# A change to a kernel

A Trainium2 kernel in raw Bass. Each change is traced through the code before it is run; then its result is given, and at the end why.

## The inputs

From the reference program:

~~~python
D_MODEL = 1024
BATCH = 1
SEQ = 512
DEPTH = 1
MIX_WIDTH = D_MODEL
RET_HEADS = 4
RET_DK = MIX_WIDTH // (2 * RET_HEADS)
RET_DV = MIX_WIDTH // (2 * RET_HEADS)
RET_WIDTH = RET_HEADS * RET_DV
RET_CHUNK = 128
DIFF_HEADS = 4
DIFF_DQK = MIX_WIDTH // (4 * DIFF_HEADS)
DIFF_DV = 2 * DIFF_DQK
DIFF_WIDTH = DIFF_HEADS * DIFF_DV
Q_BLOCK = 128
IN_SPLITS = [RET_HEADS * RET_DK, RET_HEADS * RET_DK, RET_WIDTH, RET_WIDTH,
             DIFF_HEADS * 2 * DIFF_DQK, DIFF_HEADS * 2 * DIFF_DQK, DIFF_WIDTH]
IN_COLS = sum(IN_SPLITS)
IN_OFFSETS = [int(o) for o in np.cumsum(IN_SPLITS)[:-1]]
PEER_HEADS = 8
PEER_TOPK = 16
N_KEYS = 128
N_EXPERTS = N_KEYS * N_KEYS
PEER_DQ = 256
PEER_TOKEN_BLOCK = 128
RMS_EPS = 1e-6
NEG_INF = -1e30
CHUNK = 64
EPS = 1e-6
N_HEADS_A = 8
N_KV_A = 2
HEAD_DIM = 64
ROT_DIM = HEAD_DIM // 4
ROPE_THETA = 500000.0
N_IDX_HEADS = 8
IDX_DIM = 32
IDX_ROT_DIM = IDX_DIM // 4
TOPK_MAX = 256
WIDTH_A = N_HEADS_A * HEAD_DIM
N_POOL_GROUPS = 4
def setup_inputs(seed=0):
    out = dict(first_inputs(seed))
    for name, value in second_inputs(seed + 1).items():
        if name != "x":
            out[name + "_2"] = value
    return out
def setup_inputs(seed=0):
    import zlib
    import numpy as np
    out = dict(_drawn_inputs(seed))
    spreads = {}
    factors = {'diff_lambda': 6.481,
     'diff_subln_g': 3.642,
     'norm_ffn_g': 3.312,
     'norm_g_2': 5.734,
     'merge_bias_2': 8.0,
     'q_norm_g_2': 8.0,
     'k_norm_g_2': 8.0}
    for name, (base, spread) in spreads.items():
        noise = np.random.default_rng([zlib.crc32(name.encode()), seed]).standard_normal(out[name].shape)
        drawn = base * np.exp(spread * noise) if base else spread * noise
        out[name] = __import__('jax').numpy.asarray(drawn.astype(out[name].dtype))
    for name, factor in factors.items():
        out[name] = (out[name] * factor).astype(out[name].dtype)
    return out
~~~

## The kernel

This version passes the check below. Parts that the changes do not touch are left out, as marked.

~~~python
from concourse import mybir
import concourse.bass as bass
import numpy as np
F32 = mybir.dt.float32
F32R = mybir.dt.float32r
F16 = mybir.dt.float16
I32 = mybir.dt.int32
U32 = mybir.dt.uint32
ALU = mybir.AluOpType
ACT = mybir.ActivationFunctionType
AX_X = mybir.AxisListType.X
P = 128
T = 512
D = 1024
TT = T // P
KT = D // P
BANK = 512
# ... lines 18 to 22 left out
PEER_HEADS, PEER_TOPK, N_KEYS = 8, 16, 128
HK = PEER_HEADS * PEER_TOPK
HP = PEER_HEADS * 2
A_HEADS, KV_HEADS, HEAD_DIM = 8, 2, 64
IDX_HEADS, IDX_DIM = 8, 32
# ... lines 28 to 30 left out
class Lane:
    def __init__(self, engine, own):
        self.engine = engine
# ... lines 34 to 37 left out
    def wait_ge(self, semaphore, value):
        if self.passed.get(semaphore.num, 0) < value:
            self.engine.wait_ge(semaphore, value)
            self.passed[semaphore.num] = value
    def step(self, instruction):
        instruction.then_inc(self.own, 1)
        self.steps += 1
        return self.steps
    def settle(self, n=None):
        self.wait_ge(self.own, self.steps if n is None else n)
class Region:
    def __init__(self, nc, start):
        self.nc, self.at = nc, start
    def tensor(self, name, shape, dtype):
        size = int(np.prod(shape[1:])) * mybir.dt.size(dtype)
        made = self.nc.alloc_sbuf_tensor_at(name, list(shape), dtype, offset=self.at)
        self.at += (size + 63) // 64 * 64
        return made
def semaphores(nc, names):
    return [nc.alloc_semaphore(name) for name in names.split()]
class Signals:
    def __init__(self, nc):
        self.tensor_step, self.scalar_step, self.vector_step, self.pool_step = semaphores(
            nc, "tensor_step scalar_step vector_step pool_step")
        self.tables_arrived, self.lambda_arrived, self.subln_arrived, self.alibi_arrived, self.decay_arrived = semaphores(
            nc, "tables_arrived lambda_arrived subln_arrived alibi_arrived decay_arrived")
        self.x_arrived = semaphores(nc, "x_arrived0 x_arrived1 x_arrived2 x_arrived3")
        self.weights_arrived = semaphores(nc, "weights_arrived0 weights_arrived1 weights_arrived2")
        self.weights_high, self.weights_low, self.multiplied = semaphores(nc, "weights_high weights_low multiplied")
        (self.norm_squared_act, self.norm_squared_dve, self.norm_mean, self.norm_root, self.norm_scale,
         self.scales_spread, self.turned, self.turned_high, self.turned_low) = semaphores(
            nc, "norm_squared_act norm_squared_dve norm_mean norm_root norm_scale scales_spread turned turned_high turned_low")
        self.evicted_act, self.evicted_dve = semaphores(nc, "evicted_act evicted_dve")
        (self.lambda_summed, self.lambda_powered, self.diff_scored, self.diff_biased,
         self.diff_powered, self.diff_softmaxed, self.diff_turned, self.diff_copied, self.diff_multiplied,
         self.diff_head_out) = semaphores(
            nc, "lambda_summed lambda_powered diff_scored diff_biased diff_powered diff_softmaxed "
                "diff_turned diff_copied diff_multiplied diff_head_out")
        (self.ret_scored, self.ret_weighted, self.ret_multiplied, self.ret_head_out, self.diff_squared,
         self.ret_squared, self.head_scaled, self.x_added) = semaphores(
            nc, "ret_scored ret_weighted ret_multiplied ret_head_out diff_squared ret_squared head_scaled x_added")
        (self.subkeys_arrived, self.query_act, self.query_dve, self.keys_scored, self.scores_act, self.scores_dve,
         self.gate_shifted, self.gate_powered, self.picked) = semaphores(
            nc, "subkeys_arrived query_act query_dve keys_scored scores_act scores_dve gate_shifted gate_powered picked")
        self.gates_cleared, self.gates_placed = semaphores(nc, "gates_cleared gates_placed")
        self.gates_added = semaphores(nc, " ".join(f"gates_added{i}" for i in range(ADDED)))
        self.picked_turned, self.picked_moved, self.hot_parts, self.gates_built, self.gates_moved, self.gates_stored = semaphores(
            nc, "picked_turned picked_moved hot_parts gates_built gates_moved gates_stored")
        self.u_arrived = semaphores(nc, "u_arrived0 u_arrived1 u_arrived2 u_arrived3")
        self.u_high, self.u_low, self.hidden_summed, self.hidden_out = semaphores(
            nc, "u_high u_low hidden_summed hidden_out")
        self.hidden_stored = semaphores(nc, "hidden_stored0 hidden_stored1 hidden_stored2")
        self.gate_arrived = semaphores(nc, "gate_arrived0 gate_arrived1")
        self.hidden_arrived = semaphores(nc, "hidden_arrived0 hidden_arrived1")
        self.v_arrived = semaphores(nc, "v_arrived0 v_arrived1")
        self.v_high, self.v_low, self.gated, self.gated_high, self.gated_low, self.v_multiplied, self.v_added = semaphores(
            nc, "v_high v_low gated gated_high gated_low v_multiplied v_added")
        self.places_ready, self.row_weighed, self.rows_added = semaphores(nc, "places_ready row_weighed rows_added")
        self.units_arrived = semaphores(nc, "units_arrived0 units_arrived1")
        self.rows_arrived = semaphores(nc, " ".join(f"rows_arrived{i}" for i in range(ROWS)))
# ... lines 98 to 105 stand in the diff
        (self.a_scored, self.a_biased, self.a_negated, self.a_powered, self.a_turned, self.a_copied,
         self.a_multiplied, self.a_head_out, self.attended) = semaphores(
            nc, "a_scored a_biased a_negated a_powered a_turned a_copied a_multiplied a_head_out attended")
        self.pooled, self.mixed_summed, self.mixed = semaphores(nc, "pooled mixed_summed mixed")
        (self.b_high, self.b_low, self.a_high_turned, self.a_high, self.a_low, self.gate_moved, self.gate_opened,
         self.branch_b, self.branch_a, self.combined, self.y_high, self.y_low, self.out_added, self.out_stored) = semaphores(
            nc, "b_high b_low a_high_turned a_high a_low gate_moved gate_opened branch_b branch_a combined y_high y_low "
                "out_added out_stored")
class Group:
    def __init__(self, chunk, chunks, rows, width, token_major, n_banks):
        self.chunk, self.chunks, self.rows, self.width = chunk, chunks, rows, width
        self.token_major, self.n_banks = token_major, n_banks
        self.tiles = chunks * rows
        self.end = chunk + chunks
class WeightStream:
    ROWS, RAW, PAIRS = 2, 3, 3
    BYTES = ROWS * BANK * 4 * (RAW + 2 * PAIRS)
    def __init__(self, region):
        shape = [P, self.ROWS * BANK]
        self.raw = [region.tensor(f"weights_raw{i}", shape, F32) for i in range(self.RAW)]
        self.high = [region.tensor(f"weights_high{i}", shape, F32R) for i in range(self.PAIRS)]
        self.low = [region.tensor(f"weights_low{i}", shape, F32R) for i in range(self.PAIRS)]
        self.chunks = []
        self.multiplied_after = []
        self.groups = {}
    def add(self, name, weights, columns, token_major, n_banks=4, first_row=0):
# ... lines 132 to 137 stand in the diff
            before = self.multiplied_after[-1] if self.chunks else 0
            self.chunks.append((view[:, k:k + rows, :], rows, width))
            self.multiplied_after.append(before + n_banks)
    def part(self, buffer, n):
        _, rows, width = self.chunks[n]
        return buffer[:, 0:rows * width].rearrange("p (k c) -> p k c", k=rows)
    def summed(self, name, i):
        g = self.groups[name]
        return self.multiplied_after[g.end - 1] - g.n_banks + i + 1
class Machine:
# ... lines 148 to 155 left out
        self.bank = [nc.alloc_psum_tensor(f"bank{i}", [P, BANK], F32) for i in range(8)]
        self.bank_freed = [None] * 8
    def await_bank(self, b):
        if self.bank_freed[b] is not None:
            self.pe.wait_ge(*self.bank_freed[b])
# ... lines 161 to 193 left out
        self.ident = region.tensor("ident", [P, P], F32)
# ... lines 195 to 203 left out
        self.stream = WeightStream(Region(nc, self.stream_at))
# ... lines 205 to 209 left out
def split_weights_scalar(m, last):
    st, act, s = m.stream, m.act, m.s
    while act.split <= min(last, m.open - 1):
        n = act.split
        act.wait_ge(s.weights_arrived[n % st.RAW], 16 * (n // st.RAW + 1))
        if n >= st.PAIRS:
            act.wait_ge(s.multiplied, st.multiplied_after[n - st.PAIRS])
        act.engine.activation(st.part(st.high[n % st.PAIRS], n), st.part(st.raw[n % st.RAW], n), ACT.Copy).then_inc(s.weights_high, 1)
# ... lines 218 to 228 left out
    engine.matmul(out, lh, rh, start=first, stop=False)
    engine.matmul(out, lh, rl, start=False, stop=False)
    return engine.matmul(out, ll, rh, start=False, stop=last)
def project_tensor(m, name, data, data_ready, banks, freed, between=None):
    st, pe, s = m.stream, m.pe, m.s
    g = st.groups[name]
    high, low = data
    for c in range(g.chunk, g.end):
        weight_high, weight_low = st.part(st.high[c % st.PAIRS], c), st.part(st.low[c % st.PAIRS], c)
        pe.wait_ge(s.weights_low, c + 1)
        for i, b in enumerate(banks):
            if c == g.chunk:
                m.await_bank(b)
            for r in range(g.rows):
                k = (c - g.chunk) * g.rows + r
                if i == 0:
                    pe.wait_ge(*data_ready(k))
                part = slice(i * P, i * P + P if g.token_major else min(i * P + P, g.width))
                if g.token_major:
                    left = (high[:, k, part], low[:, k, part])
                    right = (weight_high[:, r, 0:g.width], weight_low[:, r, 0:g.width])
                    out = m.bank[b][:, 0:g.width]
                else:
                    left = (weight_high[:, r, part], weight_low[:, r, part])
                    right = (high[:, k, :], low[:, k, :])
                    out = m.bank[b][0:part.stop - part.start, :]
                done = three_products(pe.engine, out, left, right, k == 0, k == g.tiles - 1)
            done.then_inc(s.multiplied, 1)
            if between is not None:
                between()
    for i, b in enumerate(banks):
        m.bank_freed[b] = freed(i)
def project_scalar(m, name, between=None, evict=None):
    g = m.stream.groups[name]
    for c in range(g.chunk, g.end):
        split_weights_scalar(m, c + 2)
        for i in range(g.n_banks):
            if evict is not None and c == g.end - 1:
                evict(i)
            if between is not None:
                between()
def project_vector(m, name, between=None, evict=None):
    g = m.stream.groups[name]
    for c in range(g.chunk, g.end):
        split_weights_vector(m, c + 2)
        for i in range(g.n_banks):
            if evict is not None and c == g.end - 1:
                evict(i)
            if between is not None:
                between()
# ... lines 279 to 287 left out
def spread_scales(m, keep, spread, scale, tiles):
    for t in tiles:
        m.dve.engine.tensor_scalar(spread[:, t, :], keep.ident[:, :], scale[:, t:t + 1], None, ALU.mult).then_inc(m.s.scales_spread, 1)
def turn_scaled(m, keep, spread, tiles_before, turned_before):
    pe, s = m.pe, m.s
    for pair in (0, 2):
        for k in range(KT):
            if pair == 0:
                m.await_bank(k)
# ... lines 297 to 303 left out
NORM_X, NORM_DIFF, NORM_RET, NORM_FFN, NORM_LAST, NORM_RESIDUAL, NORM_KV, NORM_Q = (1, 2), 3, 4, (5, 6), (7, 8, 9), 10, 11, 12
LAST_TILES = (slice(0, 1), slice(1, 3), slice(3, 4))
# ... lines 306 to 331 left out
        self.nothing = region.tensor("nothing", [P, CLEARED], F32)
# ... lines 333 to 363 left out
    rows = m.dram["x"].rearrange("(t p) d -> p t d", p=P)
# ... lines 365 to 370 left out
def mixing_tensor(m, keep, b):
    pe, s = m.pe, m.s
    ident = keep.ident[:, :]
    pe.wait_ge(s.tables_arrived, 80)
    turn_scaled(m, keep, b.spread, 0, 0)
    def gather(name, banks, between=None):
        project_tensor(m, name, (b.h_high, b.h_low), lambda k: (s.turned_low, k + 1), banks,
                       lambda i: evicted(m, name, i), between)
# ... lines 379 to 382 left out
    def score(i):
# ... lines 384 to 387 left out
        m.await_bank(4)
        m.await_bank(5)
# ... lines 390 to 394 left out
    def weigh(i):
        h, t = DIFF_ITEMS[i]
        pe.wait_ge(s.diff_softmaxed, i + 1)
        m.await_bank(6)
# ... lines 399 to 401 left out
        m.bank_freed[6] = (s.diff_copied, i + 1)
    def multiply(i):
# ... lines 404 to 407 left out
        if t == 0:
            m.await_bank(7)
# ... lines 410 to 433 left out
    def retention():
        for h in range(RET_HEADS):
            for j in range(TT):
                n = (TT - j) * P
                m.await_bank(4 + j % 2)
# ... lines 439 to 446 left out
            m.await_bank(out)
# ... lines 448 to 461 left out
    def turn_mix(k, bank, rows):
        m.await_bank(bank)
# ... lines 464 to 467 left out
        m.bank_freed[bank] = (s.turned_low, KT + k + 1)
# ... lines 469 to 480 left out
def mixing_scalar(m, keep, b):
    act, s, dram = m.act, m.s, m.dram
    x = keep.x
    rows = dram["x"].rearrange("(t p) d -> p t d", p=P)
    for t in (1, 3):
        act.engine.dma_start(x[:, t, :], rows[:, t, :]).then_inc(s.x_arrived[t], 16)
    act.engine.dma_start(keep.ident[:, :], dram["identity"]).then_inc(s.tables_arrived, 16)
# ... lines 488 to 505 left out
    for k in range(KT):
        act.wait_ge(s.turned, k + 1)
        act.engine.activation(b.h_high[:, k, :], m.bank[k][:, :], ACT.Copy, scale=keep.gains[0][:, k:k + 1]).then_inc(s.turned_high, 1)
    act.engine.dma_start(keep.alibi[:, :], dram["alibi"]).then_inc(s.alibi_arrived, 16)
    act.engine.dma_start(keep.decay[:, :], dram["decay"]).then_inc(s.decay_arrived, 16)
    def evict(name, i, out, source, func=ACT.Copy, scale=1.0):
        act.wait_ge(s.multiplied, m.stream.summed(name, i))
        act.engine.activation(out, source, func, scale=scale).then_inc(s.evicted_act, 1)
# ... lines 514 to 537 left out
    def attention():
        for i in range(len(DIFF_ITEMS) + 4):
# ... lines 540 to 548 left out
            if 0 <= i - 4 < len(DIFF_ITEMS) and DIFF_ITEMS[i - 4][1] == TT - 1:
                h = DIFF_ITEMS[i - 4][0]
                act.wait_ge(s.diff_multiplied, i - 4 + 1)
                act.engine.activation(b.mix[:, :, h * P:h * P + P], m.bank[7][:, :].rearrange("p (t v) -> p t v", t=TT),
                                      ACT.Copy).then_inc(s.diff_head_out, 1)
                heads_out.append(h)
            if 0 <= i - 3 < len(DIFF_ITEMS):
# ... lines 556 to 560 left out
                act.engine.activation(b.turned_weights[w % 2][:, 0:n], m.bank[6][:, 0:n], ACT.Copy).then_inc(s.diff_copied, 1)
# ... lines 562 to 578 left out
    def retention():
        for h in range(RET_HEADS):
# ... lines 581 to 584 left out
            act.engine.activation(b.mix[:, :, BANK + h * P:BANK + h * P + P], m.bank[out][:, :].rearrange("p (t v) -> p t v", t=TT),
                                  ACT.Copy).then_inc(s.ret_head_out, 1)
# ... lines 587 to 594 left out
    def split_mix(k, bank):
        act.wait_ge(s.turned, KT + k + 1)
        act.engine.activation(b.mix_high[:, k, :], m.bank[bank][:, :], ACT.Copy).then_inc(s.turned_high, 1)
    act.wait_ge(s.multiplied, m.stream.summed("ret_gate", 3))
# ... lines 599 to 618 left out
def mixing_vector(m, keep, b):
# ... lines 620 to 645 left out
    def evict(name, i, out, source):
        dve.wait_ge(s.multiplied, m.stream.summed(name, i))
# ... lines 648 to 781 left out
ROWS, UNITS = 8, 8
ADDED, BUILT = 2, 2
TA = ADDED * P
HOT = 16
BLOCKS = P // HOT
BATCH = 4
TWO = 2
# ... lines 789 to 843 left out
        rows = [P, HOT // TWO, N_KEYS, TWO]
# ... lines 845 to 948 left out
def choose_tensor(m, keep, p):
    pe, s = m.pe, m.s
    yield
    for t in range(TT):
        for n in range(CHOICE_STEPS + 6):
            if t == BUILT + 1 and n == 3:
                b = GATE_BANKS[0]
                pe.wait_ge(s.picked, t)
                m.await_bank(b)
# ... lines 958 to 962 left out
def choose_scalar(m, keep, p):
    act, s = m.act, m.s
    yield
    for t in range(TT):
        for n in range(CHOICE_STEPS + 6):
# ... lines 968 to 970 left out
            if t == BUILT + 1 and n == 5:
                act.wait_ge(s.picked_turned, 1)
                for i in range(3):
                    act.engine.activation(p.chosen[i][:, :], m.bank[GATE_BANKS[0]][:, i * P:i * P + P], ACT.Copy).then_inc(s.picked_moved, 1)
# ... lines 975 to 1048 left out
        both = p.picked[:, 0:2, :].rearrange("p a k -> p (a k)")
# ... lines 1050 to 1058 left out
    first, both = (tile[:, :] for tile in p.place_value)
# ... lines 1060 to 1073 left out
    dve.step(v.scalar_tensor_tensor(out=both, in0=key2, scalar=float(of_key2), in1=first, op0=ALU.mult, op1=ALU.add))
# ... lines 1075 to 1077 left out
        dve.step(v.scalar_tensor_tensor(out=first, in0=key1, scalar=float(N_KEYS), in1=key2, op0=ALU.mult, op1=ALU.add))
# ... lines 1079 to 1084 left out
def clear_gates(m, b):
# ... lines 1086 to 1090 left out
    for i in range(CLEARINGS):
        pool.wait_ge(s.multiplied, 4 * (i + 1))
# ... lines 1093 to 1098 left out
    def add(t, head):
        pool.wait_ge(s.gates_placed, t + 1)
        if head:
            pool.wait_ge(s.gates_added[t], 16 * PEER_TOPK * head)
        for i in range(head * PEER_TOPK, (head + 1) * PEER_TOPK):
            pool.engine.indirect_dma_start(gates, bass.IndirectOffsetOnAxis(p.slot_place[t][:, i:i + 1], 0), p.slot_gate[t][:, i:i + 1], None,
                                           compute_op=ALU.add).then_inc(s.gates_added[t], 16)
# ... lines 1106 to 1111 left out
def gates_tensor(m, keep, p):
# ... lines 1113 to 1115 left out
    for n in range(BLOCKS):
        for q in range(HOT // BATCH):
            b = GATE_BANKS[q % 4]
            pe.wait_ge(s.hot_parts, 2 * n + 2)
            m.await_bank(b)
# ... lines 1121 to 1129 left out
def gates_scalar(m, keep, p):
# ... lines 1131 to 1135 left out
    for n in range(BLOCKS):
        for q in range(HOT // BATCH):
            at = n * HOT + q * BATCH
            act.wait_ge(s.gates_built, 4 * n + q + 1)
            act.engine.activation(p.stage[:, :, at:at + BATCH], m.bank[GATE_BANKS[q % 4]][:, :].rearrange("p (t k) -> p k t", t=BATCH),
                                  ACT.Copy, scale=1.0 / GATE_SCALE).then_inc(s.gates_moved, 1)
# ... lines 1142 to 1147 left out
def gates_vector(m, keep, p):
# ... lines 1149 to 1151 left out
    shape = [P, HOT // TWO, N_KEYS, TWO]
# ... lines 1153 to 1157 left out
    dve.step(v.scalar_tensor_tensor(out=p.parts[1][:, :], in0=gate[:, :], scalar=GATE_SCALE, in1=p.parts[0][:, :],
                                    op0=ALU.mult, op1=ALU.subtract))
# ... lines 1160 to 1203 left out
def hidden_tensor(m, keep, p, background, following):
    pe, s = m.pe, m.s
    yield
    for j in range(N_KEYS):
# ... lines 1208 to 1210 left out
        m.await_bank(b)
# ... lines 1212 to 1227 left out
def hidden_scalar(m, keep, p, background, following):
    act, s = m.act, m.s
    def split(j):
# ... lines 1231 to 1233 left out
        act.engine.activation(p.u_high[j % U_PAIRS][:, :, :], p.u_raw[j % U_RAW][:, :, :], ACT.Copy).then_inc(s.u_high, 1)
    act.wait_ge(s.multiplied, m.stream.summed("wq3", 3))
# ... lines 1236 to 1348 left out
def combine_tensor(m, keep, p):
# ... lines 1350 to 1352 left out
    for n in range(STEPS):
# ... lines 1354 to 1360 left out
        for half, t in HALF_TILES:
            if t:
                b = COMBINE_BANKS[DENSE * half + t - 1]
                if n == 0:
                    m.await_bank(b)
# ... lines 1366 to 1375 left out
def combine_scalar(m, keep, p):
    act, s = m.act, m.s
    def split_values(n):
# ... lines 1379 to 1381 left out
        act.engine.activation(p.v_pair[n % 2][0][:, :, :], p.v_raw[n % 2][:, :, :], ACT.Copy).then_inc(s.v_high, 1)
    def split_gated(g):
# ... lines 1384 to 1386 left out
        act.engine.activation(p.w_pair[g % 2][0][:, :, :], p.hidden_in[g % 2][:, :, :], ACT.Copy).then_inc(s.gated_high, 1)
# ... lines 1388 to 1471 left out
TWO_PI = 2.0 * float(np.pi)
TURN = (6.28125, float(np.float32(1.9350051879882812e-03)), 0.0)
TURN = (TURN[0], TURN[1], TWO_PI - TURN[0] - TURN[1])
ROUND = 1.5 * 2.0 ** 23
# ... lines 1476 to 1492 stand in the diff
        outs = Region(nc, keep.rows_at)
        self.z_a = outs.tensor("z_a", [P, TT, T], F32)
        self.mixed = outs.tensor("z_b", [P, 4, T], F32)
# ... lines 1496 to 1500 left out
        self.relus = [outs.tensor(f"relu{i}", [P, T], F32) for i in range(2)]
# ... lines 1502 to 1508 left out
        self.head_gain = outs.tensor("head_gain", [P, 2, HEAD_DIM], F32)
# ... lines 1510 to 1515 left out
        self.turns = outs.tensor("turns", [P, TT, FREQS], F32)
        self.cosine, self.sine = (outs.tensor(n, [P, TT, FREQS], F32) for n in ("cosine", "sine"))
        self.both_gains = outs.tensor("both_gains", [P, KT], F32)
# ... lines 1519 to 1525 stand in the diff
        self.bias = rows.tensor("bias", [P, TT, T], F32)
        assert rows.at == p.values_at
        self.h_high = rows.tensor("h2_high", [P, KT, T], F32R)
# ... lines 1529 to 1534 left out
        self.kiw = rows.tensor("ki_wi", [P, TT, COLUMNS], F32)
# ... lines 1536 to 1551 left out
        self.keys_twice = work.tensor("keys_twice", [P, TT, 4, HEAD_DIM], F32)
# ... lines 1553 to 1557 left out
        self.y_low = late.tensor("y_low", [P, KT, T], F32R)
        assert late.at == p.values_at
        over_index = Region(nc, index_at)
        self.b_high = over_index.tensor("b_high", [P, 4, T], F32R)
# ... lines 1562 to 1568 stand in the diff
        self.gained = small_columns(keep.norm_small)
    def norm_columns(self, heads):
        return (self.small[:, i, 0:TT * heads] for i in range(3))
def between(spare, *works):
    def pieces():
# ... lines 1574 to 1577 left out
    return pieces
# ... lines 1579 to 1634 left out
def two_pool(m, w):
# ... lines 1636 to 1641 left out
    pool.wait_ge(s.made, MADE["u_b"] + 4)
# ... lines 1643 to 1648 left out
        step = 1
# ... lines 1650 to 1659 left out
def two_tensor(m, keep, w, combining):
    pe, s = m.pe, m.s
    ident = keep.ident[:, :]
    for _ in combining:
        pass
    def turn(t, columns):
        pe.wait_ge(s.scales_spread, 2 * TT + t + 1)
        for k in columns:
            b = TURN_BANKS[k]
            if t == 0:
                m.await_bank(b)
            step = pe.engine.matmul(m.bank[b][:, t * P:t * P + P], keep.x[:, t, k * P:k * P + P], w.spread[:, t, :],
                                    start=True, stop=True)
            if t == TT - 1:
                step.then_inc(s.turned, 1)
                m.bank_freed[b] = (s.turned_low, 3 * KT + k + 1)
    for columns in (range(TURN_FIRST), range(TURN_FIRST, KT)):
        for t in range(TT - 1):
            turn(t, columns)
    turn(TT - 1, range(KT))
    def h_ready(k):
# ... lines 1681 to 1696 stand in the diff
        for t in range(TT):
            step = pe.engine.transpose(m.bank[b][:, t * P:t * P + P], source(t), ident)
        step.then_inc(s.two_turned, 1)
        m.bank_freed[b] = (s.two_moved, MOVED[n])
    def keys_and_index():
        yield from norm_costs(KV_HEADS)
        yield 4.5
        for g in range(KV_HEADS):
            pe.wait_ge(s.keys_twice, 4)
            turn_out(TURN_KEYS + g, lambda t: w.keys_twice[:, t, 2 * g:2 * g + 2, :].rearrange("p a d -> p (a d)"))
            yield 0.1
# ... lines 1708 to 1714 stand in the diff
        turn_out(TURN_INDEX_K, lambda t: w.index_k_four[:, t, :, :].rearrange("p a d -> p (a d)"))
        yield 2.4
    def scoring():
        for t in range(1, TT):
            n = (t + 1) * P
            for head in range(IDX_HEADS):
                m.await_bank(6)
                pe.wait_ge(s.two_moved, MOVED[TURN_INDEX_K])
# ... lines 1723 to 1731 left out
    def prepare():
        yield from norm_costs(A_HEADS)
        yield 5.5
        for c in range(4):
            pe.wait_ge(s.rotated, 4)
            turn_out(TURN_Q + c, lambda t: w.q[:, t, c * P:c * P + P])
            yield 0.1
    def score(i):
# ... lines 1740 to 1742 left out
        m.await_bank(b)
        pe.wait_ge(s.two_moved, MOVED[TURN_Q + 3])
        pe.engine.matmul(m.bank[b][:, 0:n], w.q_turned[:, head // 2, t * P:t * P + P], w.keys[:, 2 * (head // 4) + head % 2, 0:n],
                         start=True, stop=True).then_inc(s.a_scored, 1)
        m.bank_freed[b] = (s.a_biased, i + 1)
    def apply(i):
        t, head = A_ITEMS[i]
        pe.wait_ge(s.a_powered, i + 1)
        m.await_bank(6)
        for j in range(t + 1):
            step = pe.engine.transpose(m.bank[6][:, j * P:j * P + P], w.weights[i % 2][:, j * P:j * P + P], ident)
        step.then_inc(s.a_turned, 1)
        m.bank_freed[6] = (s.a_copied, i + 1)
    def multiply(i):
        t, head = A_ITEMS[i]
        pe.wait_ge(s.a_copied, i + 1)
        if head == 0:
            m.await_bank(7)
# ... lines 1761 to 1767 stand in the diff
    def mixing():
        for g in range(4):
            m.await_bank(6)
            pe.wait_ge(s.pooled, g + 1)
            pe.engine.matmul(m.bank[6][:, :], w.pool_weights[:, g, :], w.pooled[:, g, :], start=True, stop=True).then_inc(s.mixed_summed, 1)
            m.bank_freed[6] = (s.mixed, g + 1)
# ... lines 1774 to 1783 left out
    for half in range(2):
# ... lines 1785 to 1796 left out
        if half == 0:
            for _ in attending:
                pass
            for k in range(4):
                m.await_bank(4 + k)
# ... lines 1802 to 1811 left out
def two_scalar(m, keep, w, combining):
# ... lines 1813 to 1856 left out
    for k in range(KT):
        act.wait_ge(s.turned, 3 * KT + k + 1)
        act.engine.activation(w.h_high[:, k, :], m.bank[TURN_BANKS[k]][:, :], ACT.Copy, scale=w.both_gains[:, k:k + 1]).then_inc(s.turned_high, 1)
    act.wait_ge(s.turned_low, 4 * KT)
    rms_scalar(m, NORM_RESIDUAL, w.last[2][:, :])
# ... lines 1862 to 1875 stand in the diff
                              ACT.Square).then_inc(s.heads_squared, 1)
        costs = norm_costs(heads)
        yield costs[0]
        yield costs[1]
        sums, scratch, scale = w.norm_columns(heads)
        rms_scalar(m, nth, scratch)
        yield costs[2]
        yield costs[3]
    def spread(n, out, parts):
        size = P // parts
        act.wait_ge(s.two_turned, n + 1)
        act.wait_ge(s.cleared, 2)
        for j in range(parts):
            part = slice(size * j, size * j + size)
            act.engine.activation(out[part, j, :], m.bank[4 + n % 4][part, :], ACT.Copy).then_inc(s.two_moved, 1)
    def move(n, out):
# ... lines 1892 to 1903 stand in the diff
            yield 0.1
        yield 2.0
        for c in range(2):
            move(TURN_INDEX_Q + c, w.index_q[:, c, :])
            yield 0.1
        act.wait_ge(s.rotated, 3)
        for again in range(4):
            act.engine.activation(w.index_k_four[:, :, again, :], w.kiw[:, :, 0:IDX_DIM], ACT.Copy).then_inc(s.index_four, 1)
# ... lines 1912 to 1914 left out
    def scoring():
        for t in range(1, TT):
            n = (t + 1) * P
            for head in range(IDX_HEADS):
# ... lines 1919 to 1922 left out
                act.engine.activation(w.relus[head % 2][:, 0:n], m.bank[6][:, 0:n], ACT.Relu).then_inc(s.index_relu, 1)
# ... lines 1924 to 1929 left out
    def prepare():
        act.wait_ge(s.norm_root, NORM_KV)
        act.wait_ge(s.rotated, 1)
        act.wait_ge(s.made, MADE["q"] + 4)
# ... lines 1934 to 1942 left out
        act.engine.activation(weights, weights, ACT.Exp, bias=w.highest[:, i:i + 1], accum_out=w.total[:, i:i + 1]).then_inc(s.a_powered, 1)
    def apply(i):
# ... lines 1945 to 1949 left out
        act.engine.activation(w.turned_weights[i % 2][:, 0:n], m.bank[6][:, 0:n], ACT.Copy).then_inc(s.a_copied, 1)
# ... lines 1951 to 1966 left out
    def add_branches(half):
        for i in range(4):
            k = 4 * half + i
            act.wait_ge(s.combined, k + 1)
            act.engine.activation(w.y_high[:, k, :], w.gate[0][:, i, :], ACT.Copy).then_inc(s.y_high, 1)
            yield
    for half in range(2):
        for branch in range(2):
            name = f"gate{half}{branch}"
            def empty(i):
                act.wait_ge(s.multiplied, m.stream.summed(name, i))
                if half == 0:
                    act.engine.activation(w.gate[branch][:, i, :], m.bank[i][:, :], ACT.Copy).then_inc(s.gate_moved, 1)
# ... lines 1980 to 1982 left out
            pieces = between(spare, mixes, attending, choosing, attending) if half == 0 else lambda: next(adding, None)
            project_scalar(m, name, pieces, empty)
        if half == 0:
            for _ in mixes:
                pass
            act.wait_ge(s.index_scored, IDX_HEADS * (TT - 1))
            act.wait_ge(s.mixed, 4)
            for k in range(4):
                act.engine.activation(w.b_high[:, k, :], w.mixed[:, k, :], ACT.Copy).then_inc(s.b_high, 1)
# ... lines 1992 to 1994 left out
        if half == 0:
            for _ in attending:
                pass
            for k in range(4):
                act.wait_ge(s.a_high_turned, k + 1)
                act.engine.activation(w.a_high[:, k, :], m.bank[4 + k][:, :], ACT.Copy).then_inc(s.a_high, 1)
# ... lines 2001 to 2010 left out
def two_vector(m, keep, w, combining):
# ... lines 2012 to 2023 left out
    shape = [P, TT, FREQS]
# ... lines 2025 to 2046 left out
    v.tensor_scalar(w.head_gain[:, 0, :], w.head_gain[:, 0, :], HEAD_DIM ** -0.5, None, ALU.mult).then_inc(s.gains_ready, 1)
# ... lines 2048 to 2055 left out
    def last_mean(i):
        tiles = LAST_TILES[i]
        dve.wait_ge(s.gained_squared, 2 * tiles.stop)
# ... lines 2059 to 2066 left out
    def last_scale(i):
        tiles = LAST_TILES[i]
# ... lines 2069 to 2088 left out
    for k in range(KT):
        dve.wait_ge(s.turned_high, 3 * KT + k + 1)
        v.scalar_tensor_tensor(out=w.h_low[:, k, :], in0=m.bank[TURN_BANKS[k]][:, :], scalar=w.both_gains[:, k:k + 1],
                               in1=w.h_high[:, k, :].bitcast(F32), op0=ALU.mult, op1=ALU.subtract).then_inc(s.turned_low, 1)
    dve.step(rms_vector(m, NORM_RESIDUAL, w.last[1][:, :], w.last[2][:, :], w.last[3][:, :], D))
    dve.settle()
    def residual():
        for t in range(TT):
# ... lines 2097 to 2105 stand in the diff
        costs = norm_costs(heads)
        dve.wait_ge(s.heads_squared, squared)
        yield costs[0]
        dve.step(v.tensor_reduce(sums, w.square[:, 0:TT * heads * HEAD_DIM].rearrange("p (a d) -> p a d", d=HEAD_DIM), AX_X, ALU.add))
        yield costs[1]
        dve.settle()
        dve.step(rms_vector(m, nth, sums, scratch, scale, HEAD_DIM))
        dve.settle()
        shape = [P, TT, heads, HEAD_DIM]
        dve.step(v.tensor_tensor(view, view, scale.rearrange("p (t h) -> p t h", t=TT).unsqueeze(3).broadcast_to(shape), ALU.mult))
        dve.settle()
        yield costs[2]
        for t in range(TT):
            dve.step(v.tensor_tensor(view[:, t, :, :], view[:, t, :, :], gain.unsqueeze(1).broadcast_to([P, heads, HEAD_DIM]), ALU.mult))
        dve.settle()
        yield costs[3]
    def rotate(nth, tensor, heads, pairs, at):
        dve.settle()
        dve.wait_ge(s.rotated, nth - 1)
        view = tensor.rearrange("p t (h d) -> p t h d", h=heads)
        one, two = view[:, :, :, 0:pairs], view[:, :, :, pairs:2 * pairs]
        shape = [P, TT, heads, pairs]
        c = w.cosine[:, :, at:at + pairs].unsqueeze(2).broadcast_to(shape)
        e = w.sine[:, :, at:at + pairs].unsqueeze(2).broadcast_to(shape)
        size = TT * heads * pairs
        parts = [w.rotary_work[:, i, 0:size].rearrange("p (t h d) -> p t h d", t=TT, h=heads) for i in range(4)]
        for out, a, factor in ((parts[0], one, c), (parts[1], two, e), (parts[2], one, e), (parts[3], two, c)):
            dve.step(v.tensor_tensor(out, a, factor, ALU.mult))
        dve.settle()
# ... lines 2135 to 2151 stand in the diff
        yield 2.4
    def first_bias():
        v.tensor_copy(w.bias[:, 0, 0:P], w.allowed[:, T - P:T]).then_inc(s.bias_ready, 1)
    def scoring():
        for t in range(1, TT):
            n = (t + 1) * P
            total = w.bias[:, t, 0:n]
            for head in range(IDX_HEADS):
                item = IDX_HEADS * (t - 1) + head
                dve.wait_ge(s.index_weight, 1)
# ... lines 2162 to 2168 left out
    def choosing_keys(t):
# ... lines 2170 to 2172 left out
        dve.wait_ge(s.index_added, IDX_HEADS * t)
# ... lines 2174 to 2188 left out
    def prepare():
        dve.wait_ge(s.made, MADE["q"] + 4)
# ... lines 2191 to 2208 left out
    def multiply(i):
# ... lines 2210 to 2217 left out
        v.tensor_tensor(w.q[:, t, :].rearrange("p (h d) -> p h d", h=A_HEADS), m.bank[7][:, :].rearrange("p (h d) -> p h d", h=A_HEADS),
                        inverse.unsqueeze(2).broadcast_to([P, A_HEADS, HEAD_DIM]), ALU.mult).then_inc(s.a_head_out, 1)
        dve.wait_ge(s.a_head_out, t + 1)
        dve.wait_ge(s.made, MADE["z_a"] + 4)
        v.tensor_tensor(w.q[:, t, :], w.q[:, t, :], w.z_a[:, t, :], ALU.mult).then_inc(s.attended, 1)
    def mixing():
        for g in range(4):
            dve.wait_ge(s.mixed_summed, g + 1)
            dve.wait_ge(s.made, MADE["z_b"] + 4)
# ... lines 2227 to 2237 left out
    def add_branches(half):
        for i in range(4):
            k = 4 * half + i
            dve.wait_ge(s.multiplied, m.stream.summed(f"branch_a{half}", i))
# ... lines 2242 to 2247 left out
    for half in range(2):
# ... lines 2249 to 2266 left out
        for i in range(4):
            dve.wait_ge(s.multiplied, m.stream.summed(f"branch_b{half}", i))
# ... lines 2269 to 2274 left out
    for half in range(2):
        project_vector(m, f"w_out_two{half}")
        for t in range(TT):
            dve.wait_ge(s.multiplied, m.stream.summed(f"w_out_two{half}", t))
            part = x[:, t, half_of(half)]
            v.tensor_tensor(part, part, m.bank[4 * half + t][:, :], ALU.add).then_inc(s.out_added, 1)
def add_weights(m, stream):
    dram = m.dram
    for name, g, token_major in (("diff_q", 4, False), ("diff_k", 5, False), ("diff_v", 6, True), ("ret_q", 0, False),
                                 ("ret_k", 1, False), ("ret_v", 2, True), ("ret_gate", 3, True)):
        stream.add(name, dram["w_in"], (g * 512, g * 512 + 512), token_major)
    for half in range(2):
        stream.add(f"w_out{half}", dram["w_out"], (half * 512, half * 512 + 512), True, first_row=4)
    for g in range(4):
# ... lines 2289 to 2296 stand in the diff
        for branch in range(2):
            at = 2600 + 1024 * branch + 512 * half
            stream.add(f"gate{half}{branch}", w, (at, at + 512), False)
        stream.add(f"branch_b{half}", dram["w_branch_b"], (half * 512, half * 512 + 512), False)
        stream.add(f"branch_a{half}", dram["w_branch_a"], (half * 512, half * 512 + 512), False)
    for half in range(2):
        stream.add(f"w_out_two{half}", dram["w_out_2"], (half * 512, half * 512 + 512), True)
# ... lines 2304 to 2362 left out
    m.stream = keep.stream
# ... lines 2364 to 2375 left out
def kernel(**inputs):
# ... lines 2377 to 2381 left out
    def columns(vector):
# ... lines 2383 to 2419 left out
~~~

## The check

Each version is built for the chip and then run in the instruction-level simulator with its race detector on. The run must end, and the outputs must be finite and agree with the reference within bounds. A version can fail by a data race, a semaphore race, a deadlock, NaN or inf, wrong values, a read of memory that it has not written, or a refusal by the build. The simulator fills memory that was never written with NaN and refuses most reads of bytes that still belong to an earlier tile. The race detector takes semaphore waits and drains, with what follows from them, as order. Queue order serves between TensorE's matmuls and transposes, except in the row-tile case below; on another engine it does not order a compute instruction's write after an earlier compute instruction's read, whatever the distance. It also counts as data races, when nothing orders them, two engines on one PSUM bank and 32-partition quadrant, reads included; two matmuls from different row tiles of one tiling mode into one bank and quadrant; and two Pool instructions in which different Q7 cores both read or both write the same 16 partitions, the cores being counted from each operand's start partition. A wait on an engine's compute instruction covers its earlier compute instructions. Most reads of SBUF or PSUM bytes last written under another tensor's name are refused, padding included.

## Change 1, to the kernel above

~~~diff
--- before.py
+++ after.py
@@ -98,8 +98,8 @@
         (self.tables_two_arrived, self.rotary_arrived, self.rotary_reduced, self.rotary_ready, self.gains_ready,
          self.last_squared, self.gained_squared, self.cleared) = semaphores(
             nc, "tables_two_arrived rotary_arrived rotary_reduced rotary_ready gains_ready last_squared gained_squared cleared")
-        (self.made, self.kiw_turned, self.kiw_moved, self.heads_squared, self.rotated, self.keys_twice, self.index_four, self.two_turned, self.two_moved, self.index_weight) = semaphores(
-            nc, "made kiw_turned kiw_moved heads_squared rotated keys_twice index_four "
+        (self.made, self.kiw_moved, self.heads_squared, self.rotated, self.keys_twice, self.index_four, self.two_turned, self.two_moved, self.index_weight) = semaphores(
+            nc, "made kiw_moved heads_squared rotated keys_twice index_four "
                 "two_turned two_moved index_weight")
         (self.index_scored, self.index_relu, self.index_added, self.bias_ready) = semaphores(
             nc, "index_scored index_relu index_added bias_ready")
@@ -132,6 +132,8 @@
         view = weights.rearrange("(k p) c -> p k c", p=P)[:, :, columns[0]:columns[1]]
         tiles, width = view.shape[1], columns[1] - columns[0]
         rows = min(tiles, self.ROWS * BANK // width)
+        while tiles % rows:
+            rows -= 1
         self.groups[name] = Group(len(self.chunks), tiles // rows, rows, width, token_major, n_banks)
         for k in range(0, tiles, rows):
             k = (k + first_row) % tiles
@@ -1476,17 +1478,18 @@
 PI_BELOW = 3.1415925
 FREQS = 12
 SPARE = 1.2
-MADE = {"kvi": 0, "u_b": 4, "z_b": 8, "z_a": 12, "q": 16}
+MADE = {"kv": 0, "index": 4, "u_b": 8, "z_b": 12, "z_a": 16, "q": 20}
 MOVED = (2, 4, 5, 6, 10, 11, 12, 13, 14)
 TURN_KEYS, TURN_INDEX_Q, TURN_INDEX_K, TURN_Q = 0, 2, 4, 5
 A_ITEMS = [(t, h) for t in range(TT) for h in range(A_HEADS)]
+QUERIES = IDX_HEADS * IDX_DIM
 COLUMNS = IDX_DIM + IDX_HEADS
 ROUNDS = K_SEL // 8
 TABLES = 9
 FIRST_CHUNKS = 3
 TURN_BANKS = (2, 3, 4, 7, 5, 0, 6, 1)
 TURN_FIRST = 6
-KIW_BANK = 2
+FIRST_BANKS = {"kv": TURN_BANKS[0:4], "index": TURN_BANKS[4:8]}
 class Two:
     def __init__(self, m, keep, p):
         nc = m.nc
@@ -1519,7 +1522,8 @@
         assert outs.at <= p.scores_at
         rows = Region(nc, p.scores_at)
         self.pooled = rows.tensor("pooled", [P, 4, T], F32)
-        self.kvi = rows.tensor("k_v_qi", [P, TT, T], F32)
+        self.kv = rows.tensor("k_v", [P, TT, 2 * P], F32)
+        self.index_rows = rows.tensor("qi", [P, TT, QUERIES], F32)
         self.q_turned = rows.tensor("q_turned", [P, 4, T], F32)
         self.keys = rows.tensor("keys", [P, 4, T], F32)
         self.q = rows.tensor("q", [P, TT, T], F32)
@@ -1562,7 +1566,6 @@
         self.b_low = over_index.tensor("b_low", [P, 4, T], F32R)
         assert over_index.at <= turned_at
         self.y_high = Region(nc, keep.rows_at).tensor("y_high", [P, KT, T], F32R)
-        self.kiw_turned = self.relus[0][0:COLUMNS, :]
         self.highest = self.small[:, 3, 0:32]
         self.total = keep.head_scale[:, 0:len(A_ITEMS)]
         self.last = small_columns(keep.norm_small[:, 5 * TT:10 * TT])
@@ -1681,16 +1684,10 @@
         return s.turned_low, 3 * KT + k + 1
     h = (w.h_high, w.h_low)
     def gather(name, pieces):
-        project_tensor(m, name, h, h_ready, range(4), lambda i: (s.made, MADE[name] + i + 1), pieces)
-    project_tensor(m, "kiw", h, h_ready, [KIW_BANK], lambda i: (s.kiw_turned, 1))
-    gather("kvi", None)
-    pe.wait_ge(s.kiw_turned, 1)
-    m.await_bank(4)
-    for t in range(TT):
-        step = pe.engine.transpose(m.bank[4][:, t * COLUMNS:(t + 1) * COLUMNS], w.kiw_turned[:, t * P:t * P + P],
-                                   ident[0:COLUMNS, 0:COLUMNS])
-    pe.step(step)
-    m.bank_freed[4] = (s.kiw_moved, 1)
+        project_tensor(m, name, h, h_ready, FIRST_BANKS.get(name, range(4)), lambda i: (s.made, MADE[name] + i + 1), pieces)
+    gather("kv", None)
+    gather("index", None)
+    pe.wait_ge(s.kiw_moved, TT)
     def turn_out(n, source):
         b = 4 + n % 4
         m.await_bank(b)
@@ -1708,7 +1705,7 @@
         yield 2.0
         for c in range(2):
             pe.wait_ge(s.rotated, 2)
-            turn_out(TURN_INDEX_Q + c, lambda t: w.kvi[:, t, 256 + c * P:256 + c * P + P])
+            turn_out(TURN_INDEX_Q + c, lambda t: w.index_rows[:, t, c * P:c * P + P])
             yield 0.1
         yield 2.5
         pe.wait_ge(s.index_four, 4)
@@ -1761,7 +1758,7 @@
         group = head // (A_HEADS // KV_HEADS)
         for j in range(t + 1):
             step = pe.engine.matmul(m.bank[7][:, head * HEAD_DIM:(head + 1) * HEAD_DIM], w.turned_weights[i % 2][:, j * P:j * P + P],
-                                    w.kvi[:, j, P + group * HEAD_DIM:P + (group + 1) * HEAD_DIM], start=(j == 0), stop=(j == t))
+                                    w.kv[:, j, P + group * HEAD_DIM:P + (group + 1) * HEAD_DIM], start=(j == 0), stop=(j == t))
         step.then_inc(s.a_multiplied, 1)
         if head == A_HEADS - 1:
             m.bank_freed[7] = (s.a_head_out, t + 1)
@@ -1862,14 +1859,12 @@
     def gather(name, tensor, pieces, func=ACT.Copy):
         def make(i):
             act.wait_ge(s.multiplied, m.stream.summed(name, i))
-            act.engine.activation(tensor[:, i, :], m.bank[i][:, :], func).then_inc(s.made, 1)
+            width = int(tensor.shape[2])
+            bank = m.bank[FIRST_BANKS.get(name, range(4))[i]]
+            act.engine.activation(tensor[:, i, :], bank[:, 0:width], func).then_inc(s.made, 1)
         project_scalar(m, name, pieces, make)
-    project_scalar(m, "kiw")
-    act.wait_ge(s.multiplied, m.stream.summed("kiw", 0))
-    act.engine.activation(w.kiw_turned, m.bank[KIW_BANK][0:COLUMNS, :], ACT.Copy).then_inc(s.kiw_turned, 1)
-    gather("kvi", w.kvi, None)
-    act.wait_ge(s.tensor_step, 1)
-    act.engine.activation(w.kiw[:, :, :], m.bank[4][:, 0:TT * COLUMNS].rearrange("p (t c) -> p t c", t=TT), ACT.Copy).then_inc(s.kiw_moved, 1)
+    gather("kv", w.kv, None)
+    gather("index", w.index_rows, None)
     def norm_heads(tensor, heads, nth, squared):
         view = tensor.rearrange("p t (h d) -> p t h d", h=heads)
         act.engine.activation(w.square[:, 0:TT * heads * HEAD_DIM].rearrange("p (t h d) -> p t h d", t=TT, h=heads), view,
@@ -1892,12 +1887,12 @@
         act.wait_ge(s.two_turned, n + 1)
         act.engine.activation(out, m.bank[4 + n % 4][:, :], ACT.Copy).then_inc(s.two_moved, 1)
     def keys_and_index():
-        act.wait_ge(s.made, MADE["kvi"] + 4)
-        yield from norm_heads(w.kvi[:, :, 0:128], KV_HEADS, NORM_KV, 1)
+        act.wait_ge(s.made, MADE["index"] + 4)
+        yield from norm_heads(w.kv[:, :, 0:128], KV_HEADS, NORM_KV, 1)
         act.wait_ge(s.rotated, 1)
         for g in range(KV_HEADS):
             for again in range(2):
-                act.engine.activation(w.keys_twice[:, :, 2 * g + again, :], w.kvi[:, :, g * 64:g * 64 + 64], ACT.Copy).then_inc(s.keys_twice, 1)
+                act.engine.activation(w.keys_twice[:, :, 2 * g + again, :], w.kv[:, :, g * 64:g * 64 + 64], ACT.Copy).then_inc(s.keys_twice, 1)
         yield 4.5
         for g in range(KV_HEADS):
             spread(TURN_KEYS + g, w.keys[:, 2 * g:2 * g + 2, :], 2)
@@ -2097,9 +2092,12 @@
             dve.step(v.scalar_tensor_tensor(out=x[:, t, :], in0=x[:, t, :], scalar=w.last[3][:, t:t + 1], in1=w.final_gain[:, :],
                                             op0=ALU.mult, op1=ALU.mult))
             yield
+    def move_keys(i):
+        dve.wait_ge(s.made, MADE["index"] + i + 1)
+        v.tensor_copy(w.kiw[:, i, :], m.bank[FIRST_BANKS["index"][i]][:, QUERIES:QUERIES + COLUMNS]).then_inc(s.kiw_moved, 1)
     scaling = residual()
-    project_vector(m, "kiw")
-    project_vector(m, "kvi", lambda: next(scaling, None))
+    project_vector(m, "kv", lambda: next(scaling, None))
+    project_vector(m, "index", None, move_keys)
     def norm_heads(tensor, heads, nth, gain, squared):
         view = tensor.rearrange("p t (h d) -> p t h d", h=heads)
         sums, scratch, scale = w.norm_columns(heads)
@@ -2135,17 +2133,17 @@
         dve.step(v.tensor_tensor(one, parts[0], parts[1], ALU.subtract))
         v.tensor_tensor(two, parts[2], parts[3], ALU.add).then_inc(s.rotated, 1)
     def keys_and_index():
-        dve.wait_ge(s.made, MADE["kvi"] + 4)
-        yield from norm_heads(w.kvi[:, :, 0:128], KV_HEADS, NORM_KV, w.head_gain[:, 1, :], 1)
-        rotate(1, w.kvi[:, :, 0:128], KV_HEADS, 8, 0)
+        dve.wait_ge(s.made, MADE["index"] + 4)
+        yield from norm_heads(w.kv[:, :, 0:128], KV_HEADS, NORM_KV, w.head_gain[:, 1, :], 1)
+        rotate(1, w.kv[:, :, 0:128], KV_HEADS, 8, 0)
         yield 4.5
         for g in range(KV_HEADS):
             yield 0.1
-        rotate(2, w.kvi[:, :, 256:512], IDX_HEADS, 4, 8)
+        rotate(2, w.index_rows[:, :, :], IDX_HEADS, 4, 8)
         yield 2.0
         for c in range(2):
             yield 0.1
-        dve.wait_ge(s.kiw_moved, 1)
+        dve.wait_ge(s.kiw_moved, TT)
         rotate(3, w.kiw[:, :, 0:IDX_DIM], 1, 4, 8)
         v.tensor_scalar(w.weight, w.weight, IDX_DIM ** -0.5 * IDX_HEADS ** -0.5, None, ALU.mult).then_inc(s.index_weight, 1)
         yield 2.5
@@ -2289,8 +2287,7 @@
         stream.add(f"wq{g}", dram["peer_wq"], (g * 512, g * 512 + 512), False)
     m.first_two = len(stream.chunks)
     w = dram["w_in_2"]
-    stream.add("kiw", w, (1024, 1064), False, n_banks=1)
-    for name, columns, token_major in (("kvi", (512, 1024), True), ("u_b", (1576, 2088), False), ("z_b", (2088, 2600), False),
+    for name, columns, token_major in (("kv", (512, 768), True), ("index", (768, 1064), True), ("u_b", (1576, 2088), False), ("z_b", (2088, 2600), False),
                                        ("z_a", (1064, 1576), True), ("q", (0, 512), True)):
         stream.add(name, w, columns, token_major)
     for half in range(2):
~~~

### Trace

1. Hunks in order.
- Signals: `kiw_turned` goes; `kiw_moved` stays.
- `WeightStream.add`: `rows` falls until it divides `tiles`.
- Constants: `MADE` has kv 0, index 4, u_b 8, z_b 12, z_a 16, q 20; new `QUERIES` = 256 and `FIRST_BANKS`; `KIW_BANK` goes.
- Two: `kvi` [P,4,512] becomes `kv` and `index_rows`, each [P,4,256]; the `kiw_turned` alias of `relus[0]` goes.
- Tensor: the kiw projection and its transposes become two token-major gathers and a wait on `kiw_moved` 4; two operands are renamed.
- Scalar: `make` picks bank and width; three kiw pieces go.
- Vector: `move_keys` fills `kiw`, with the wait at 4.
- add_weights: (512,768) and (768,1064), both token-major.

2. Chunk shapes. For kv the width is 256, so rows = min(8, 1024//256) = 4: two chunks of 1024 elements, exactly `ROWS * BANK`. For index the width is 296: 1024//296 = 3, 8 % 3 = 2, so rows becomes 2: four chunks of 592 elements. For width 512 over 8 or 4 tiles rows is 2 and divides already, so other groups keep their shapes. With rows 2, `k` runs 0, 2, 4, 6 in `project_tensor` as (c - chunk)*2 + r, which matches the loaded rows. Output widths 256 and 296 fit the 512 fp32 of a bank.

3. Do the columns mean the same? Before, 512..1024 held k 128, v 128 and index queries 256, and 1024..1064 held 32 key and 8 weight columns. Now kv is 512..768. Index is 768..1064, so queries are 0..255 and the rest 256..295. `move_keys` reads `QUERIES:QUERIES + COLUMNS` = 256:296, forty columns. The old path projected features by tokens and transposed back; the new one is token-major directly, so `kiw[:, t, :]` holds the same values.

4. Space. `kvi` took 4*512*4 = 8192 bytes; the two new tensors take 4096 each, both multiples of 64. `assert rows.at == p.values_at` sees the same address.

5. First use of the banks. `TURN_BANKS[0:4]` is 2, 3, 4, 7, whose `bank_freed` is turned_low 3*KT + 1..4. Index takes 5, 0, 6, 1, freed at 3*KT + 5..8. A kv matmul into bank 2 may run while ScalarE or VectorE still drains bank 5: different banks. `turned_low` for k follows `turned_high` for k by the VectorE wait in that loop, so both readers of bank k are past. No conflict here.

6. Two readers of an index bank is the main question. ScalarE reads [:, 0:256] of bank 5 and increments `made` to 5; VectorE runs `dve.wait_ge(s.made, MADE["index"] + i + 1)`, which is 5 for i = 0, and then reads the same bank. The Trainium skill's PSUM page makes even read beside read on one bank and quadrant a collision; the wait orders them. For i = 1 VectorE waits for 6 before bank 0; for i = 3, 8 before bank 1. While VectorE reads bank i, ScalarE can be only on a later bank.

7. Does `bank_freed` for index miss the VectorE reader? It records only made 5..8. A TensorE write into bank 5 at made 5 would race with the copy. But after `gather("index", None)` stands `pe.wait_ge(s.kiw_moved, TT)`, and each of the four copies increments once. Every later TensorE instruction, turn_out on banks 4..7 and u_b on 0..3, stands behind it. The gap is filled by that wait.

8. `made` by number. ScalarE emits kv 1..4, index 5..8, then the rest from 9. TensorE's freed value for u_b is 8 + i + 1, matching `MADE["u_b"]`; the Pool wait `MADE["u_b"] + 4` is 12. Other printed consumers index the same dictionary. Where u_b, z_b, z_a and q are gathered is partly left out; printed z_a is [P,4,512], so width 512 reads the whole bank as before.

9. Could the new wait deadlock? In index's last chunk, local 5, ScalarE and VectorE first split chunks 6 and 7. Chunk 7 waits `multiplied_after` of local chunk 4, which TensorE finishes without any eviction. Local 5 was split at c = 3. TensorE then completes local 5, ScalarE's `make(i)` waits `summed("index", i)`, VectorE follows on `made`, and `kiw_moved` reaches 4. TensorE's wait clears. At the start kv's c = 0 asks for chunks 0, 1, 2, the `FIRST_CHUNKS` of three. The loading lines and `m.open` are left out.

10. Does `residual()` still finish? The generator has four yields, one per t. kv gives 2 chunks * 4 banks = 8 calls, more than four. All scaling is issued during kv's first chunk.

11. `kiw` contents. Four copies fill [P,4,40] completely. VectorE waits `kiw_moved` TT before `rotate(3, ...)` and the in-place scaling of `w.weight`, so its own read after write has a semaphore. ScalarE reads `kiw` after `rotated` 3. Earlier users of those bytes: the copy follows `made`, hence multiplied, hence all earlier TensorE work, and ScalarE's earlier work. VectorE's own earlier work is settled by `dve.settle()` before `residual`. Pool's past use there is in left-out lines.

12. Removed order. ScalarE's `wait_ge(s.tensor_step, 1)` is gone together with its `pe.step`; the printed code has no other wait on `tensor_step`. ScalarE still waits the index group's `multiplied`, so TensorE's past is covered. `relus[0]` is now first written by the Relu itself, before its reader. No printed wait on `kiw_turned` remains.

13. Renamed reads. `w.kv[:, :, 0:128]` is normed and rotated after made 8, covering kv's 4. `index_rows` splits into 8 heads of 32; transposes take c*128 up to 256 behind `rotated` 2. The value matmul reads kv columns 128..255, all written by ScalarE under that name. Operands are legal: VectorE takes one PSUM input and writes fp32 SBUF; the moving operand is 296 wide.

14. Weighing. The riskiest new access is the VectorE read of the index banks between ScalarE's read and TensorE's reuse; `made` closes the first side and `pe.wait_ge(s.kiw_moved, TT)` the other. Counts, columns and space agree. What remains is unseen: loading and Pool lines. The forecast is a pass.

Verdict before the run: it passes the check (chance of passing: 86 in 100).

### Result

The version passed the check. It also gave the right result on a Trainium2 chip.

## Why change 1 passed

A near version failed with a data race:

~~~text
PsumBankConflict: PSUM bank conflict (core 0): DVE READ(bank5) and the earlier Activation READ(bank5) both use PSUM bank 5, partitions 0-31, and nothing orders them: the earlier instruction is Activation instruction #677 and engine DVE is only synchronized with Activation instructions through #676.
Prior Instruction I-12741 : ACT Activation wait:S[multiplied]>=229 out=[dt.float32@qi_206_set:[[1024, 128], [1, 256]]] in=[dt.float32@bank5_set:[[512, 128], [1, 256]], 0, 1, 0] func=ActivationFunctionType.Copy  update:S[made]++1
[cut]
~~~

From that version to this one:

~~~diff
--- before.py
+++ after.py
@@ -2094,5 +2094,5 @@
             yield
     def move_keys(i):
-        dve.wait_ge(s.multiplied, m.stream.summed("index", i))
+        dve.wait_ge(s.made, MADE["index"] + i + 1)
         v.tensor_copy(w.kiw[:, i, :], m.bank[FIRST_BANKS["index"][i]][:, QUERIES:QUERIES + COLUMNS]).then_inc(s.kiw_moved, 1)
     scaling = residual()
~~~

`FIRST_BANKS["index"]` names banks 5, 0, 6 and 1, and each now has two readers: ScalarE's `make` takes `bank[:, 0:width]` (256 columns), VectorE's `move_keys` takes `QUERIES:QUERIES + COLUMNS` (256 to 295). Disjoint columns do not help: the Trainium skill's page on PSUM says two engines on one bank and 32-partition quadrant collide, two reads included.

The line that holds is `dve.wait_ge(s.made, MADE["index"] + i + 1)`: 5 to 8, each reached only when ScalarE's read of that bank has completed.

The near version waited on `s.multiplied` instead. That proves TensorE has filled the bank, which is exactly what ScalarE waits for too (the message shows `wait:S[multiplied]>=229`), so both reads were released together. The message names the pair: DVE READ and Activation READ of bank5, with DVE synchronized only through Activation #676 while the read is #677, which increments `made`. Only that wait differs.

The other side, TensorE writing the bank again, is held by `pe.wait_ge(s.kiw_moved, TT)`: `bank_freed` records only `made`, but all four copies must finish before any later TensorE instruction. A version without this wait was not run.

The trace in hindsight. Step 6 decided it, with step 7 closing the reuse. One detail is false and one is incomplete. Step 6's "ScalarE can be only on a later bank" is true but says nothing at i = 3: bank 1 is the last of the group, and what protects it from later traffic is step 7's wait. Step 9's "first split chunks 6 and 7" contradicts `split_weights_scalar(m, c + 2)`: local 4 already asks for chunk 6, so local 5 adds only 7 unless the unseen `m.open` holds it back; the wait it derives for chunk 7 is right. Steps 8, 9 and 11 left gathers, loading and Pool lines open; the simulator's pass settles these for its check, and the chip run gave the right result.

To carry over. When a change gives one PSUM bank and 32-partition quadrant a second reading engine, check that one reader waits on the other's completion and not merely on the matmul that feeds both, and that TensorE's reuse waits for the last reader.
